# A change to a kernel

A Trainium2 kernel in raw Bass. Each change is traced through the code before it is run; then its result is given, and at the end why.

## The inputs

From the reference program:

~~~python
D_MODEL = 1024
BATCH = 1
SEQ = 512
DEPTH = 4
N_MIXERS = 3
EXPAND = 2
D_INNER = EXPAND * D_MODEL
CONF_KERNEL = 31
SHORT_KERNEL = 3
FOX_HEADS = 16
FOX_HEAD_DIM = D_INNER // FOX_HEADS
Q_BLOCK = 128
NORM_EPS = 1e-6
N_A = (DEPTH + 2) // 3
N_B = (DEPTH + 1) // 3
N_C = DEPTH // 3
DEPTH_2 = 1
HEAD_DIM = 64
N_HEADS_A = 8
N_IDX_HEADS = 8
IDX_DIM = 32
TOPK_TOKENS = 256
N_HEADS_B = 8
N_KV_GROUPS_B = 2
HEADS_PER_GROUP = N_HEADS_B // N_KV_GROUPS_B
CMP_BLOCK = 32
CMP_STRIDE = 16
CMP_HIDDEN = 128
SLC_BLOCK = 64
N_SLC_BLOCKS = 16
WINDOW = 512
FORCED_SCORE = 1.0e4
N_BUCKETS = 32
MAX_DISTANCE = 128
D_FF = 4 * D_MODEL
Q_BLOCK_A = 128
Q_BLOCK_B = 64
EPS = 1e-6
W_QA = N_HEADS_A * HEAD_DIM
W_KA = HEAD_DIM
W_VA = HEAD_DIM
W_QI = N_IDX_HEADS * IDX_DIM
W_KI = IDX_DIM
W_WI = N_IDX_HEADS
W_QB = N_HEADS_B * HEAD_DIM
W_KVB = 6 * N_KV_GROUPS_B * HEAD_DIM
W_GB = 3 * N_HEADS_B
W_GATE = 2 * D_MODEL
_drawn_inputs = setup_inputs
def setup_inputs(seed=0):
    out = dict(first_inputs(seed))
    for name, value in second_inputs(seed + 1).items():
        if name != "x":
            out[name + "_2"] = value
    return out
def setup_inputs(seed=0):
    import zlib
    import numpy as np
    out = dict(_drawn_inputs(seed))
    spreads = {}
    factors = {'a_conv_b': 3.935,
     'a_ln_b': 7.112,
     'b_q_norm': 3.692,
     'b_k_norm': 4.119,
     'norm_mix_2': 5.909,
     'cmp_pe_k_2': 8.0,
     'cmp_pe_v_2': 4.081,
     'norm_mlp_2': 3.504,
     'norm_final_2': 2.719}
    for name, (base, spread) in spreads.items():
        noise = np.random.default_rng([zlib.crc32(name.encode()), seed]).standard_normal(out[name].shape)
        drawn = base * np.exp(spread * noise) if base else spread * noise
        out[name] = __import__('jax').numpy.asarray(drawn.astype(out[name].dtype))
    for name, factor in factors.items():
        out[name] = (out[name] * factor).astype(out[name].dtype)
    return out
~~~

## The kernel

This version passes the check below. Parts that the changes do not touch are left out, as marked.

~~~python
from contextlib import ExitStack
import numpy as np
import concourse.bass as bass
from concourse import mybir
ALU = mybir.AluOpType
ACT = mybir.ActivationFunctionType
F32 = mybir.dt.float32
F32R = mybir.dt.float32r
P = 128
T = 512
NB = T // P
D = 1024
# ... lines 13 to 22 left out
OFF = [0, 128, 384, 768]
class Signal:
    def __init__(self, sem):
        self.sem, self.n, self.at = sem, 0, {}
# ... lines 27 to 29 left out
    def then_inc(self, signal, *key, by=1):
        if self.ins is not None:
            self.ins.then_inc(signal.sem, by)
            return
        assert key not in signal.at, key
        signal.n += by
        signal.at[key] = signal.n
class Engine:
    def __init__(self, e):
        self.e, self.seen = e, {}
    def wait_ge(self, signal, *key):
        if self.e is not None and self.seen.get(signal, 0) < signal.at[key]:
            self.seen[signal] = signal.at[key]
            self.e.wait_ge(signal.sem, signal.at[key])
    def mm(self, o, l, r, first, last):
        return Op(None if self.e is None else self.e.matmul(o, l, r, start=first, stop=last, skip_group_check=True))
    def turn(self, o, i, identity):
        return Op(None if self.e is None else self.e.transpose(o, i, identity))
    def act(self, o, i, f, **kw):
        return Op(None if self.e is None else self.e.activation(o, i, f, **kw))
    def tt(self, o, a, b, op):
        return Op(None if self.e is None else self.e.tensor_tensor(o, a, b, op))
    def ts(self, o, a, s1, s2, op0, op1=None):
        if op1 is None:
            return Op(None if self.e is None else self.e.tensor_scalar(o, a, s1, None, op0))
        return Op(None if self.e is None else self.e.tensor_scalar(o, a, s1, s2, op0, op1))
    def stt(self, o, a, s, b, op0, op1):
        return Op(None if self.e is None else self.e.scalar_tensor_tensor(o, a, s, b, op0, op1))
    def copy(self, o, i):
        return Op(None if self.e is None else self.e.tensor_copy(o, i))
# ... lines 60 to 62 left out
        return Op(None if self.e is None else self.e.affine_select(out=o, in_=o, compare_op=op, fill=fill, base=0, pattern=pattern,
                                                  channel_multiplier=step))
    def reciprocal(self, o, i):
        return Op(None if self.e is None else self.e.reciprocal(o, i))
# ... lines 67 to 76 left out
    def ttr(self, o, a, b, scale, start, op0, op1, acc):
        return Op(None if self.e is None else self.e.tensor_tensor_reduce(o, a, b, scale, start, op0, op1, acc))
    def dma(self, o, i):
        return Op(None if self.e is None else self.e.dma_start(o, i))
def build_program(nc, x, a_norm, a_w_in, a_conv_w, a_conv_b, a_ln_g, a_ln_b, a_w_out, b_norm,
# ... lines 82 to 85 left out
    with ctx:
# ... lines 87 to 94 left out
        WR = sb("WR", 2 * 2048)
# ... lines 96 to 99 left out
        identr = sb("identr", P, F32R)
        caus = sb("caus", P)
        MR = sb("MR", 1280, F32R)
        ident = sb("ident", P)
# ... lines 104 to 111 left out
        HT = sb("HT", 2 * T)
        SQ = sb("SQ", 2 * T)
        DG = sb("DG", 2 * T)
        AR = sb("AR", 21600)
        banks = [ctx.enter_context(nc.psum_tensor(f"ps{i}", [P, T], F32)) for i in range(8)]
        def t3(ap, a):
            return ap.rearrange("p (a b) -> p a b", a=a)
# ... lines 119 to 126 left out
        RB, RB2 = halfs(HT)
        SQS, DGS = halfs(SQ), halfs(DG)
        small_of, small_at = {}, [0]
        def small(n, *key):
            if key not in small_of:
                if small_at[0] + n > 512:
                    small_at[0] = 0
                small_of[key] = SM[:, small_at[0]:small_at[0] + n]
                small_at[0] += n
            return small_of[key]
# ... lines 137 to 146 left out
        for name, _, n in VA_ROWS:
            va[name] = VA[:, NVA:NVA + n]
            NVA += n
        for n, (name, _) in enumerate(VB_ROWS):
# ... lines 151 to 205 left out
        for i in range(8):
            cols(w2in, (2240 + 256 * i, 256), used=(s_g, "gate", 2 * i + 1))
# ... lines 208 to 215 left out
        def chunk_width(i):
            kind, _, what, _ = specs[i]
            if kind == "in":
                return sum(n for _, n in what)
            return sum(n for _, n in what[0]) if kind == "deep" else 512
# ... lines 221 to 231 left out
        w_landed = [sig("w_landed0"), sig("w_landed1")]
        w_hi, w_lo = sig("w_hi"), sig("w_lo")
        def load_chunk(sp, i):
            kind, w, what, _ = specs[i]
            slot = WR[:, (i % 2) * 2048:(i % 2 + 1) * 2048]
# ... lines 237 to 242 stand in the diff
                if kind == "deep":
                    src = src[:, what[1]:what[1] + 4, :]
                o = 0
                for n, (c0, width) in enumerate(runs):
                    sp.dma(dst[:, :, o:o + width], src[:, :, c0:c0 + width]).then_inc(
                        w_landed[i % 2], i, n - len(runs), by=16)
                    o += width
            elif kind == "out":
                sp.dma(slot.rearrange("p (k c) -> p k c", k=2), src[:, what:what + 2, :]).then_inc(
                    w_landed[i % 2], i, -1, by=16)
            else:
                sp.dma(slot.rearrange("p (k c) -> p k c", k=4), src[:, :, what:what + 512]).then_inc(
                    w_landed[i % 2], i, -1, by=16)
        def split_hi(act, i):
            if i < len(specs):
                for n, (r, h) in enumerate(zip(halves(WR, i), halves(WH, i))):
# ... lines 259 to 261 left out
                    act.act(h, r, ACT.Copy).then_inc(w_hi, i, n)
        def split_lo(pool, i):
            if i < len(specs):
                for n, (r, h, l) in enumerate(zip(halves(WR, i), halves(WH, i), halves(WL, i))):
                    pool.wait_ge(w_hi, i, n)
                    pool.tt(l, r, h, ALU.subtract).then_inc(w_lo, i, n)
# ... lines 268 to 270 left out
        def gemm(pe, i, half, o, gen):
            pe.wait_ge(w_lo, i, half)
# ... lines 273 to 279 left out
        def gemm_tokens(pe, i, part, tb, o, gen):
            sl = slice(tb * P, (tb + 1) * P)
            for n in range(2):
                pe.wait_ge(w_lo, i, n)
# ... lines 284 to 292 left out
        def rsqrt_vector(dve, name, src, n, scale):
            v, s, y, a, b, c, r = (small(n, name, i) for i in range(7))
            dve.ts(v, src, scale, EPS, ALU.mult, ALU.add).then_inc(rs_dve, name, "v")
            dve.wait_ge(rs_act, name)
            dve.reciprocal(y, s).then_inc(rs_dve, name, "y")
# ... lines 298 to 422 left out
        def project_tensor(pe, p, first):
            nk, c0 = TILES[p], first
            def add(k, n):
# ... lines 426 to 480 left out
        def setup_sync(sp):
# ... lines 482 to 491 left out
            for j in range(2):
                rows = a_conv_w[j].rearrange("k (t p) -> (k t) p", p=P)
# ... lines 494 to 803 left out
        def conv_scalar(act, j, at):
# ... lines 805 to 814 left out
            for i in at["start"]:
# ... lines 816 to 819 left out
                if POOL_TAPS[i] == PAD:
                    act.act(acc_of(i), U[i][:, PAD:], ACT.Identity, scale=conv_w(j, PAD, i),
                            bias=a_vec("conv_b", j, i)).then_inc(a_prod, j, i, "start")
# ... lines 823 to 1235 left out
        def layer_b_scalar(act):
# ... lines 1237 to 1257 left out
            for h in range(18):
# ... lines 1259 to 1275 left out
                if 1 <= h <= 16:
                    for i in range(NB):
                        act.wait_ge(b_ttr, h - 1, i)
                        act.act(BP[i], BP[i], ACT.Exp, scale=-1.0, bias=small(1, "b_max", h - 1, i),
                                accum_out=small(4, "b_sum", h - 1)[:, i:i + 1]).then_inc(b_exp, h - 1, i)
# ... lines 1281 to 1396 left out
        def layer_c_scalar(act):
            for i in range(KE):
# ... lines 1399 to 1406 left out
                act.act(CY[i], CU[i % 2][:, 2:], ACT.Copy, scale=va["c_conv"][:, 32 + i:33 + i]).then_inc(c_y, i)
# ... lines 1408 to 1426 left out
        s_row, s_tokv, s_gate, s_fix = sig("s_row"), sig("s_tokv"), sig("s_gate"), sig("s_fix")
        s_i, s_relu, s_acc, s_top, s_mask = (sig(n) for n in ("s_i", "s_relu", "s_acc", "s_top", "s_mask"))
        s_w1 = [sig("s_w1k"), sig("s_w1v")]
        s_w2, s_tab = sig("s_w2"), [sig("s_tab_b"), sig("s_tab_a0"), sig("s_tab_a1")]
        s_pe, s_pek, s_c, s_cst, s_gelu, s_ck = (sig(n) for n in ("s_pe", "s_pek", "s_c", "s_cst", "s_gelu", "s_ck"))
        s_cs, s_cp, s_cexp, s_ct, s_cev = (sig(n) for n in ("s_cs", "s_cp", "s_cexp", "s_ct", "s_cev"))
        u_s, u_ttr, u_exp, u_sh, u_t, u_ev = (sig(n) for n in ("u_s", "u_ttr", "u_exp", "u_sh", "u_t", "u_ev"))
        u_w, u_o, s_step = sig("u_w"), sig("u_o"), sig("s_step")
# ... lines 1435 to 1437 left out
        def take(n):
            taken[0] += n
            return ar(taken[0] - n, n)
        BIAS = take(8 * T)
        QA, QB = [take(T) for _ in range(4)], [take(T) for _ in range(4)]
        KA = take(T)
        KS, KW = [take(T) for _ in range(2)], [take(T) for _ in range(2)]
        VAA, VS, VW = take(NB * 64), take(NB * P), take(NB * P)
        S = take(1280)
        PC, PCT = take(NB * 256), take(2 * T)
        CK, CV = take(64), take(P)
        W2K, W2V = take(128), take(64)
# ... lines 1450 to 1457 stand in the diff
        RL = [take(T) for _ in range(2)]
        PES = [take(P) for _ in range(2)]
        W1 = [BIAS[:, i * 2048:(i + 1) * 2048] for i in range(2)]
        KC, VC = PC, PCT
        GT = [ar((16 + n) * T) for n in range(16)]
        MIX = [BIAS[:, n * T:(n + 1) * T] for n in range(8)]
        G3 = G.rearrange("p (b k) -> p k b", b=NB)
# ... lines 1465 to 1489 stand in the diff
                at, pp = IDX.index((i, h)), 32 * (h % 4)
                if at >= 2:
                    pe.wait_ge(s_relu, at - 2)
                else:
                    pe.wait_ge(s_tokv, 2 + at, 4)
                pe.wait_ge(s_row, "qi", h // 4)
                pe.wait_ge(s_row, "ki")
                pe.mm(banks[6 + h % 2][:, 0:n], QI[h // 4][pp:pp + 32, i * P:(i + 1) * P], KI[pp:pp + 32, 0:n],
# ... lines 1498 to 1506 left out
        def index_vector(dve, i, heads):
            n = (i + 1) * P
            acc = S[:, OFF[i]:OFF[i] + n]
            for h in heads:
                at, w = IDX.index((i, h)), WI[:, i * 8 + h:i * 8 + h + 1]
                dve.wait_ge(s_relu, at)
                if h == 0:
                    dve.wait_ge(s_tokv, i, 0)
                    dve.ts(acc, RL[at % 2][:, 0:n], w, None, ALU.mult).then_inc(s_acc, at)
                else:
                    dve.wait_ge(s_acc, at - 1)
                    dve.stt(acc, RL[at % 2][:, 0:n], w, acc, ALU.mult, ALU.add).then_inc(s_acc, at)
        def index_gpsimd(pool, i):
            pool.wait_ge(s_acc, IDX.index((i, 7)))
            a = S[:, OFF[i] + i * P:OFF[i] + (i + 1) * P]
            pool.select(a, ALU.is_ge, -3e38, [[-1, P]], 1).then_inc(s_fix, i)
# ... lines 1523 to 1525 left out
        BEST = best_steps(1, 2) + best_steps(3)
        def best_vector(dve, at, count, end):
            while count and at[0] < end:
                what, i, turn = BEST[at[0]]
                at[0] += 1
                count -= 1
                acc = S[:, OFF[i]:OFF[i] + (i + 1) * P]
                m = M8[:, 16 * i + 8 * (turn % 2):16 * i + 8 * (turn % 2) + 8]
                if what == "max":
                    if turn:
                        dve.wait_ge(s_top, "replace", i, turn - 1)
                    else:
                        dve.wait_ge(s_fix, i)
                    dve.max(m, acc).then_inc(s_top, what, i, turn)
                elif what == "replace":
                    dve.wait_ge(s_top, "max", i, turn)
                    dve.match_replace(acc, m, acc, -3.4e38).then_inc(s_top, what, i, turn)
                else:
                    dve.wait_ge(s_top, "replace", i, 15)
                    dve.ts(MR[:, OFF[i]:OFF[i] + (i + 1) * P], acc, -3.3e38, NEG, ALU.is_gt, ALU.mult).then_inc(
                        s_mask, i)
# ... lines 1547 to 1574 left out
        def compress_rest_scalar(act, n, *dst):
            for at, (g, o) in enumerate(dst):
# ... lines 1577 to 1579 left out
                act.act(o, banks[4][:, g * 31:g * 31 + 31], ACT.Gelu_apprx_tanh, bias=small(1, "cst", n)).then_inc(
                    s_gelu, n, at)
        def compressed_tensor(pe, i):
            pe.wait_ge(s_ck, 1)
            pe.wait_ge(s_row, "qb", 3)
            ncmp = 8 * i + 7
            for h in range(8):
# ... lines 1587 to 1589 left out
                elif h < 2 and i >= 2:
                    pe.wait_ge(s_cp, i - 2, h)
# ... lines 1592 to 1596 left out
        def compressed_vector(dve, i):
            ncmp, pc = 8 * i + 7, compressed_probs(i)
            c0 = 128 * i + 96
            bias = t3(BIAS, 8)[:, :, c0 - 16 * (ncmp - 1):c0 + 1:16][:, :, ::-1]
            mx, sm, rv = (small(8, "cmp", n, i) for n in range(3))
            dve.wait_ge(s_cs, i)
            dve.wait_ge(s_tab[0])
            dve.wait_ge(consts, "s_zero", 2)
            for half in range(2):
                bl = banks[4 + 2 * (i % 2) + half][:, 0:128].rearrange("p (h c) -> p h c", h=4)[:, :, 0:ncmp]
                dve.tt(pc[:, half::2, :], bl, bias[:, half::2, :], ALU.add).then_inc(s_cp, i, half)
            dve.wait_ge(s_cp, i, 1)
            dve.reduce(mx, pc, ALU.max).then_inc(s_cp, i, 2)
            dve.wait_ge(s_cp, i, 2)
            dve.ts(mx, mx, -1e29, None, ALU.max).then_inc(s_cp, i, 3)
            dve.wait_ge(s_cp, i, 3)
            dve.tt(pc, pc, mx.unsqueeze(2).broadcast_to([P, 8, ncmp]), ALU.subtract).then_inc(s_cp, i, 4)
            dve.wait_ge(s_cexp, i)
            dve.reduce(sm, pc, ALU.add).then_inc(s_cp, i, 5)
            dve.wait_ge(s_cp, i, 5)
            dve.ts(sm, sm, 1e-30, None, ALU.max).then_inc(s_cp, i, 6)
            dve.wait_ge(s_cp, i, 6)
            dve.reciprocal(rv, sm).then_inc(s_cp, i, 7)
            dve.wait_ge(s_cp, i, 7)
            dve.wait_ge(s_gate, "g")
            dve.tt(rv, rv, G[:, i * 24:i * 24 + 8], ALU.mult).then_inc(s_cp, i, 8)
            dve.wait_ge(s_cp, i, 8)
            dve.tt(pc, pc, rv.unsqueeze(2).broadcast_to([P, 8, ncmp]), ALU.mult).then_inc(s_cp, i, 9)
        def compressed_scalar(act, i):
            act.wait_ge(s_cp, i, 4)
            act.act(compressed_probs(i), compressed_probs(i), ACT.Exp).then_inc(s_cexp, i)
        def turned_tensor(pe, i):
            b = banks[(2, 3, 6, 7)[i]]
            pe.wait_ge(s_cp, i, 9)
            if i < 2:
                pe.wait_ge(s_row, "kk", i, 3)
            else:
                pe.wait_ge(s_cp, 3, i - 2)
            for g in range(2):
                op = pe.turn(b[:, g * P:(g + 1) * P], PC[:, i * 256 + g * P:i * 256 + (g + 1) * P], ident[:, :])
            op.then_inc(s_ct, i)
        def turned_scalar(act, i):
            act.wait_ge(s_ct, i)
# ... lines 1640 to 1725 stand in the diff
            for half in range(2):
                pe.wait_ge(x_new, 3, half)
                gemm(pe, CS0, half, banks[half][:, :], gen).then_inc(s_g, "qi", half)
            pe.wait_ge(x_new, 3, 4)
            rms_tensor(pe, 4, banks[4], SQUARES[4])
# ... lines 1731 to 1742 left out
            pe.wait_ge(s_row, "ka")
            gemm(pe, C_KV, 0, banks[2][:, :], gen).then_inc(s_g, "kv", 0)
            pe.wait_ge(s_row, "ki")
            gemm(pe, C_KV, 1, banks[3][:, :], gen).then_inc(s_g, "kv", 1)
            index_tensor(pe, 1, range(4))
            pe.wait_ge(s_row, "kv", 0, 3)
# ... lines 1749 to 1751 left out
            pe.wait_ge(s_row, "kv", 1, 3)
# ... lines 1753 to 1755 left out
            pe.wait_ge(s_row, "qi", 0)
# ... lines 1757 to 1759 left out
            pe.wait_ge(s_row, "qi", 1)
# ... lines 1761 to 1763 left out
            pe.wait_ge(s_row, "qb", 0)
# ... lines 1765 to 1768 left out
            pe.mm(banks[4][:, 0:64], W2K, HK, True, True).then_inc(s_c, "k")
            pe.wait_ge(s_cst, 1)
            for g in range(2):
                op = pe.mm(banks[5][:, g * 64:(g + 1) * 64], HV[:, g * 128:(g + 1) * 128], W2V, g == 0, True)
            op.then_inc(s_c, "v")
            index_tensor(pe, 3, range(4, 8))
            pe.wait_ge(s_row, "qb", 1)
            gemm(pe, C_QB + 1, 1, banks[1][:, :], gen).then_inc(s_g, "qb", 3)
            for j in range(2):
                for half in range(2):
                    pe.wait_ge(s_row, "qa" if j else "qb", half if j else 2 + half)
                    gemm(pe, C_QA + j, half, banks[half][:, :], gen).then_inc(s_g, "qa", 2 * j + half)
                    if half == 0:
                        if j:
                            turned_tensor(pe, 0)
# ... lines 1784 to 1820 stand in the diff
                    continue
                wh, wl = halves(WH, i)[half], halves(WL, i)[half]
                pe.wait_ge(w_lo, i, half)
                for k in range(8):
                    pe.mm(o, wh[:, k, :], hs(HH, k), k == 0, False)
                    pe.mm(o, wh[:, k, :], hs(HL, k), False, False)
                    pe.mm(o, wl[:, k, :], hs(HH, k), False, k == 7).then_inc(s_g, *(("step", k) if k < 7 else ("gate", n)))
            for quad in range(2):
                for br in range(2):
                    i = C_BR + 2 * quad + br
                    for n in range(4):
                        half, cc, b = n // 2, (n % 2) * P, banks[4 * br + n][:, :]
                        if quad:
                            pe.wait_ge(s_br_v, 0, br, n)
# ... lines 1835 to 1843 stand in the diff
                            pe.wait_ge(s_olv if s % 2 else s_olp, s)
                            wh, wl = halves(WH, i)[half][:, k, cc:cc + P], halves(WL, i)[half][:, k, cc:cc + P]
                            pe.mm(b, wh, hs(HH, s), k == 0, False)
                            pe.mm(b, wl, hs(HH, s), False, False)
                            op = pe.mm(b, wh, hs(HL, s), False, k == 3)
                        op.then_inc(s_br, quad, br, n)
            project_tensor(pe, 4, FIRST_F - 4)
        def rows_vector(dve, o, b, *key):
            dve.wait_ge(s_g, *GEMM_OF[key])
            dve.wait_ge(rb_made, 4)
            dve.tt(o, b[:, :], RB, ALU.mult).then_inc(s_row, *key)
        GEMM_OF = {("qi", 0): ("qi", 0), ("qi", 1): ("qi", 1), ("ka",): ("ka", 0), ("ki",): ("ka", 1)}
        def keys_vector(dve, half, o, b):
            for g in range(2):
                r = slice(64 * g, 64 * g + 64)
                dve.wait_ge(s_g, "kv", half)
                dve.tt(o[0:64, g * T:(g + 1) * T], b[r, :], RB[r, :], ALU.mult).then_inc(s_row, "kv", half, 2 * g)
                dve.tt(o[64:128, g * T:(g + 1) * T - 1], b[r, 1:T], RB[r, 1:T], ALU.mult).then_inc(
                    s_row, "kv", half, 2 * g + 1)
        def twice_vector(dve, half, o, b):
            for g in range(2):
                r = slice(64 * g, 64 * g + 64)
                for side in range(2):
                    dve.wait_ge(s_g, "kk", half)
                    dve.tt(o[g][64 * side:64 * side + 64, :], b[r, :], RB[r, :], ALU.mult).then_inc(
                        s_row, "kk", half, 2 * g + side)
        def queries_vector(dve, name, n, o):
            dve.wait_ge(s_g, name, n)
            dve.wait_ge(r_sum, 4)
            dve.stt(o, banks[n % 2][:, :], 0.125, RB, ALU.mult, ALU.mult).then_inc(s_row, name, n)
        def second_vector(dve):
# ... lines 1875 to 1880 left out
            for tb in range(NB):
                b, r = banks[4 + tb], RT[:, tb:tb + 1]
                dve.wait_ge(s_tok, 1, tb)
                dve.ts(WI[:, tb * 8:(tb + 1) * 8], b[:, 344:352], r, 8 ** -0.5 * 32 ** -0.5, ALU.mult, ALU.mult).then_inc(
                    s_tokv, tb, 0)
                dve.ts(VS[:, tb * P:(tb + 1) * P], b[:, 0:128], r, None, ALU.mult).then_inc(s_tokv, tb, 1)
                dve.ts(VW[:, tb * P:(tb + 1) * P], b[:, 128:256], r, None, ALU.mult).then_inc(s_tokv, tb, 2)
                dve.ts(G[:, tb * 24:(tb + 1) * 24], b[:, 256:280], r, None, ALU.mult).then_inc(s_tokv, tb, 3)
                dve.ts(VAA[:, tb * 64:(tb + 1) * 64], b[:, 280:344], r, None, ALU.mult).then_inc(s_tokv, tb, 4)
# ... lines 1890 to 1892 left out
            twice_vector(dve, 0, KS, banks[2])
            compress_vector(dve, 0)
            index_vector(dve, 1, range(4, 8))
            twice_vector(dve, 1, KW, banks[3])
            compress_rest_vector(dve, 0)
            index_vector(dve, 2, range(4))
            queries_vector(dve, "qb", 0, QB[0])
            compress_vector(dve, 1)
            index_vector(dve, 2, range(4, 8))
            queries_vector(dve, "qb", 1, QB[1])
            best_vector(dve, at, 6, 66)
            compress_rest_vector(dve, 1)
            index_vector(dve, 3, range(4))
            queries_vector(dve, "qb", 2, QB[2])
            best_vector(dve, at, 8, 66)
            dve.wait_ge(s_c, "k")
            dve.copy(CK, banks[4][:, 0:64]).then_inc(s_ck, 0)
            dve.wait_ge(s_c, "v")
            dve.copy(CV, banks[5][:, 0:128]).then_inc(s_ck, 1)
            index_vector(dve, 3, range(4, 8))
            queries_vector(dve, "qb", 3, QB[3])
            best_vector(dve, at, 8, 66)
            for j in range(2):
                for half in range(2):
                    queries_vector(dve, "qa", 2 * j + half, QA[2 * j + half])
                    best_vector(dve, at, (12, 12, 8, 0)[2 * j + half], len(BEST))
# ... lines 1919 to 1939 stand in the diff
                    for s in range(1, 8, 2):
# ... lines 1941 to 1947 stand in the diff
                    for n in range(4):
                        gt = GT[8 * br + 4 * quad + n]
                        dve.wait_ge(s_br, quad, br, n)
                        dve.wait_ge(s_gs, 8 * br + 4 * quad + n)
                        dve.tt(gt, banks[4 * br + n][:, :], gt, ALU.mult).then_inc(s_br_v, quad, br, n)
# ... lines 1953 to 1956 left out
        def second_scalar(act):
# ... lines 1958 to 1974 left out
            compress_rest_scalar(act, 1, *((g, HV[:, g * 128 + r * 32:g * 128 + r * 32 + 31])
# ... lines 1976 to 1979 left out
            for j in range(2):
                split_hi(act, C_QA + j + 1)
                if j:
                    turned_scalar(act, 0)
# ... lines 1984 to 2015 stand in the diff
            for n in range(4):
                split_hi(act, C_BR + n + 1)
            for k in range(KD):
                act.wait_ge(s_mix, k)
# ... lines 2020 to 2024 left out
        def table_gpsimd(pool, n, h0, first, count):
            src = bass.AP(scratch.tensor, (h0 + first) * NDIST, [[1, P], [NDIST, count], [1, T]])
            pool.wait_ge(bias_out)
            pool.dma(t3(BIAS, 8)[:, first:first + count, :], src).then_inc(s_tab[n], by=16)
        def second_gpsimd(pool):
# ... lines 2030 to 2034 left out
            for n, (w, pe_) in enumerate(((w1_k, pe_k), (w1_v, pe_v))):
                pool.dma(t3(W1[n], 16), w[0].rearrange("(l p) n -> p l n", p=P)).then_inc(s_w1[n], 0, by=16)
# ... lines 2037 to 2041 left out
            pool.memset(HV, 0.0).then_inc(consts, "s_zero", 1)
# ... lines 2043 to 2049 left out
            pool.wait_ge(s_c, 1, "rest")
            table_gpsimd(pool, 0, 8, 0, 8)
            pool.memset(PC, 0.0).then_inc(consts, "s_zero", 2)
            split_lo(pool, C_QB + 2)
            index_gpsimd(pool, 3)
# ... lines 2055 to 2061 stand in the diff
                split_lo(pool, C_GATE + n + 1)
            for s in range(0, 8, 2):
                pool.wait_ge(s_ohi, s)
                pool.tt(hs(HL, s), (QA + QB)[s], hs(HH, s), ALU.subtract).then_inc(s_olp, s)
            for n in range(4):
                split_lo(pool, C_BR + n + 1)
                if n % 2:
                    for m in range(4):
# ... lines 2070 to 2072 left out
                        pool.tt(MIX[k], GT[k], GT[8 + k], ALU.add).then_inc(s_mix, k)
# ... lines 2074 to 2095 left out
        def feed_forward_vector(dve):
            rms_vector(dve, 5, banks[6], 1)
            for n in range(32):
                dve.wait_ge(f_relu, n)
                dve.wait_ge(rb2_made, 5)
                dve.tt(FH[n], FR[n % 2], RB2, ALU.mult).then_inc(f_v, n, 0)
# ... lines 2102 to 2167 left out
        def sync_program(e):
            sp = Engine(e)
# ... lines 2170 to 2223 left out
        def _(eng):
            sync_program(eng)
        @block.tensor
        def _(eng):
            tensor_program(eng)
        @block.vector
        def _(eng):
            vector_program(eng)
        @block.scalar
        def _(eng):
            scalar_program(eng)
        @block.gpsimd
        def _(eng):
# ... lines 2237 to 2241 left out
def kernel(**inputs):
# ... lines 2243 to 2246 left out
    for name in _INS:
        a = np.ascontiguousarray(inputs[name])
        arrays[f"in_{name}"] = a
        args.append(nc.dram_tensor(f"in_{name}", a.shape, mybir.dt.from_np(a.dtype), kind="ExternalInput").ap())
    onehot = np.zeros((33, NDIST), np.float32)
    ends = BUCKET_AT[1:] + [NDIST]
    for n, (first, end) in enumerate(zip(BUCKET_AT, ends)):
# ... lines 2254 to 2256 left out
    args.append(nc.dram_tensor("in_onehot", onehot.shape, mybir.dt.float32, kind="ExternalInput").ap())
    args.append(nc.dram_tensor("out_y", (1, T, D), mybir.dt.float32, kind="ExternalOutput").ap())
# ... lines 2259 to 2261 left out
~~~

## The check

Each version is built for the chip and then run in the instruction-level simulator with its race detector on. The run must end, and the outputs must be finite and agree with the reference within bounds. A version can fail by a data race, a semaphore race, a deadlock, NaN or inf, wrong values, a read of memory that it has not written, or a refusal by the build. The simulator fills memory that was never written with NaN and refuses most reads of bytes that still belong to an earlier tile.

## Change 1, to the kernel above

~~~diff
--- before.py
+++ after.py
@@ -237,6 +237,8 @@
             src = w.rearrange("(k p) n -> p k n", p=P)
             if i >= 2:
                 sp.wait_ge(w_lo, i - 2, len(halves(WR, i - 2)) - 1)
+            if i == C_GATE + 2:
+                sp.wait_ge(u_t, 11, 0, 1)
             if kind in ("in", "deep"):
                 dst = slot.rearrange("p (k c) -> p k c", k=8 if kind == "in" else 4)
                 runs = what if kind == "in" else what[0]
@@ -1450,8 +1452,8 @@
         WI, G = take(NB * 8), take(NB * 24)
         HK, HV, PEK, M8 = take(64), take(256), take(64), take(64)
         over = taken[0]
-        SPT = take(1280)
-        SP = [take((i % 4 + 1) * P) for i in range(12)]
+        SPT = [take(1280) for _ in range(2)]
+        SETS = [[[take((i + 1) * P) for i in range(NB)] for _ in range(2)]]
         taken[0] = over
         QI = [take(T) for _ in range(2)]
         KI = take(T)
@@ -1465,25 +1467,35 @@
         CS0 = FIRST_S
         C_KV, C_KK, C_QB, C_QA, C_GATE, C_BR = CS0 + 4, CS0 + 5, CS0 + 6, CS0 + 8, CS0 + 10, CS0 + 18
         IDX = [(1, h) for h in range(8)] + [(2, h) for h in range(8)] + [(3, h) for h in range(8)]
-        class Unit:
+        def scattered(tile, second):
+            return [tile[:, 896:1024], second, tile[:, 512:896], tile[:, 0:512]]
+        SETS.append([scattered(SQ, RB2[:, 0:256]), scattered(DG, RB2[:, 256:512])])
+        W_FREE = WR[:, (C_GATE % 2) * 2048:(C_GATE % 2) * 2048 + 1280]
+        SETS.append([scattered(PC, HV), [W_FREE[:, OFF[i]:OFF[i] + (i + 1) * P] for i in range(NB)]])
+        T_OFF = [256, 0, 384, 768]
+        class Pair:
             def __init__(self, n):
-                self.n, self.h = n, n // 2 if n < 16 else n - 16
-                self.branch = n % 2 if n < 16 else 2
-                g, self.row = self.h // 4, 64 * (self.h % 2)
-                rows = slice(self.row, self.row + 64)
-                q = (QB if n < 16 else QA)[self.h // 2]
-                self.q = self.out = q[rows, :]
-                self.k = KA[rows, :] if n >= 16 else (KS, KW)[self.branch][g][rows, :]
-                self.gate = G3[:, 8 * (self.branch + 1) + self.h, :] if n < 16 else None
-                self.bias, self.bank = BIAS[:, self.h * T:(self.h + 1) * T], banks[self.h % 2]
+                self.n = n
+                self.pair, self.branch = (n // 2, n % 2) if n < 8 else (n - 8, 2)
+                self.g = self.pair // 2
+                self.q = self.out = (QB if n < 8 else QA)[self.pair]
+                self.k = KA if n >= 8 else (KS, KW)[self.branch][self.g]
+                h = 8 * (self.branch + 1) + 2 * self.pair
+                self.gate = G3[:, h:h + 2, :] if n < 8 else None
+                self.bias = [BIAS[:, (2 * self.pair + e) * T:(2 * self.pair + e + 1) * T] for e in range(2)]
+                self.bank = banks[self.pair % 2]
                 self.first, self.last = self.branch != 1, self.branch != 0
-                self.p = [SP[4 * (n % 3) + i] for i in range(NB)]
+                self.p = SETS[n % 3]
             def v(self, k):
                 if self.branch == 2:
                     return VAA[:, k * 64:(k + 1) * 64]
-                g = self.h // 4
-                return (VS, VW)[self.branch][:, k * P + g * 64:k * P + (g + 1) * 64]
-        UNITS = [Unit(n) for n in range(24)]
+                return (VS, VW)[self.branch][:, k * P + self.g * 64:k * P + (self.g + 1) * 64]
+            def scores(self, i, e):
+                b = ((4, 5), (2, 3))[(self.n + (i == 2)) % 2][e]
+                c = 256 if i == 0 else 0
+                return banks[b][:, c:c + (i + 1) * P]
+        PAIRS = [Pair(n) for n in range(12)]
+        BLOCKS = ((3, 0), (3, 1), (2, 0), (2, 1), (1, 0), (0, 0), (1, 1), (0, 1))
         def index_tensor(pe, i, heads):
             n = (i + 1) * P
             for h in heads:
@@ -1640,86 +1652,105 @@
             act.wait_ge(s_c, 1, "rest")
             act.act(PCT.rearrange("p (g t) -> p g t", g=2)[:, :, i * P:(i + 1) * P],
                     banks[(2, 3, 6, 7)[i]][:, 0:256].rearrange("p (g t) -> p g t", g=2), ACT.Copy).then_inc(s_cev, i)
-        def unit_scores_tensor(pe, u, i):
-            n, b = (i + 1) * P, banks[(4, 5, 2, 3)[i]]
-            if u.n:
-                pe.wait_ge(u_ttr, u.n - 1, i)
-            elif i < 2:
-                pe.wait_ge(s_cp, 2, i)
-            else:
-                pe.wait_ge(s_cev, i - 2)
-            if u.n < 16:
+        def rows_of(e):
+            return slice(64 * e, 64 * e + 64)
+        def pair_scores_tensor(pe, u, i):
+            n = (i + 1) * P
+            for e in range(2):
+                if i == 1:
+                    pe.wait_ge(u_ttr, u.n, 3, e)
+                elif u.n and i:
+                    pe.wait_ge(u_ttr, u.n - 1, 2 if i == 3 else 0, e)
+                elif i:
+                    pe.wait_ge(*((s_cp, 2, e) if i == 3 else (s_cev, e)))
+            if u.n < 8:
                 pe.wait_ge(s_row, "qb", 3)
                 pe.wait_ge(s_row, "kk", 1, 3)
             else:
                 pe.wait_ge(s_row, "qa", 3)
                 pe.wait_ge(s_row, "ka")
-            op = pe.mm(b[:, 0:n], u.q[:, i * P:(i + 1) * P], u.k[:, 0:n], True, u.n < 16 or i == 0)
-            if u.n >= 16 and i:
+            masked = u.n >= 8 and i
+            for e in range(2):
+                op = pe.mm(u.scores(i, e), u.q[rows_of(e), i * P:(i + 1) * P], u.k[rows_of(e), 0:n], True, not masked)
+                if not masked:
+                    op.then_inc(u_s, u.n, i, e)
+            if masked:
                 pe.wait_ge(s_mask, i)
-                op = pe.mm(b[:, 0:n], identr[:, :], MR[:, OFF[i]:OFF[i] + n], False, True)
-            op.then_inc(u_s, u.n, i)
-        def unit_scores_vector(dve, u, i):
+                for e in range(2):
+                    pe.mm(u.scores(i, e), identr[:, :], MR[:, OFF[i]:OFF[i] + n], False, True).then_inc(u_s, u.n, i, e)
+        def pair_scores_vector(dve, u, i, e):
             n = (i + 1) * P
-            dve.wait_ge(u_s, u.n, i)
-            dve.wait_ge(s_tab[0 if u.n < 16 else 1 if u.n < 20 else 2])
+            dve.wait_ge(u_s, u.n, i, e)
+            dve.wait_ge(s_tab[0 if u.n < 8 else 1 if u.n < 10 else 2])
             dve.wait_ge(s_acc, len(IDX) - 1)
             if u.n >= 3:
-                dve.wait_ge(u_t, u.n - 3, i)
-            dve.ttr(u.p[i], banks[(4, 5, 2, 3)[i]][:, 0:n], u.bias[:, 0:n][:, ::-1], -1.0, 3e38, ALU.add, ALU.min,
-                    small(1, "u_max", u.n, i)).then_inc(u_ttr, u.n, i)
-        def unit_scores_scalar(act, u, i):
-            act.wait_ge(u_ttr, u.n, i)
-            act.act(u.p[i], u.p[i], ACT.Exp, scale=-1.0, bias=small(1, "u_max", u.n, i),
-                    accum_out=small(4, "u_sum", u.n)[:, i:i + 1]).then_inc(u_exp, u.n, i)
-        def unit_shares_vector(dve, u):
-            for i in range(NB):
-                dve.wait_ge(u_exp, u.n, i)
-            r = small(4, "u_r", u.n)
-            dve.reciprocal(r, small(4, "u_sum", u.n)).then_inc(u_sh, u.n, "r")
+                dve.wait_ge(u_t, u.n - 3, i, e)
+            elif u.n == 2:
+                dve.wait_ge(s_ct, 3)
+                dve.wait_ge(s_c, "v")
+                dve.wait_ge(w_lo, C_GATE, 1)
+            dve.ttr(u.p[e][i], u.scores(i, e), u.bias[e][:, 0:n][:, ::-1], -1.0, 3e38, ALU.add, ALU.min,
+                    small(1, "u_max", u.n, i, e)).then_inc(u_ttr, u.n, i, e)
+        def pair_scores_scalar(act, u, i, e):
+            act.wait_ge(u_ttr, u.n, i, e)
+            act.act(u.p[e][i], u.p[e][i], ACT.Exp, scale=-1.0, bias=small(1, "u_max", u.n, i, e),
+                    accum_out=small(8, "u_sum", u.n)[:, 4 * e + i:4 * e + i + 1]).then_inc(u_exp, u.n, i, e)
+        def pair_shares_vector(dve, u):
+            for i, e in BLOCKS:
+                dve.wait_ge(u_exp, u.n, i, e)
+            r = small(8, "u_r", u.n)
+            dve.reciprocal(r, small(8, "u_sum", u.n)).then_inc(u_sh, u.n, "r")
             dve.wait_ge(u_sh, u.n, "r")
             if u.gate is not None:
                 dve.wait_ge(s_gate, "g")
-                dve.tt(r, r, u.gate, ALU.mult).then_inc(u_sh, u.n, "g")
+                dve.tt(t3(r, 2), t3(r, 2), u.gate, ALU.mult).then_inc(u_sh, u.n, "g")
                 dve.wait_ge(u_sh, u.n, "g")
-            for i in range(NB):
-                dve.ts(u.p[i], u.p[i], r[:, i:i + 1], None, ALU.mult).then_inc(u_sh, u.n, i)
-        def unit_turn_tensor(pe, u, i):
-            pe.wait_ge(u_sh, u.n, i)
-            if i >= 2:
-                pe.wait_ge(u_ev, u.n, i - 2)
-            elif u.n:
-                pe.wait_ge(u_ev, u.n - 1, i + 2)
-            else:
-                pe.wait_ge(s_cev, i + 2)
-            for k in range(i + 1):
-                op = pe.turn(banks[6 + i % 2][:, k * P:(k + 1) * P], u.p[i][:, k * P:(k + 1) * P], ident[:, :])
-            op.then_inc(u_t, u.n, i)
-        def unit_turn_scalar(act, u, i):
-            n = (i + 1) * P
-            act.wait_ge(u_t, u.n, i)
+            for i, e in BLOCKS:
+                dve.ts(u.p[e][i], u.p[e][i], r[:, 4 * e + i:4 * e + i + 1], None, ALU.mult).then_inc(u_sh, u.n, i, e)
+        def pair_turn_tensor(pe, u, i):
+            for e in range(2):
+                if i < 3:
+                    pe.wait_ge(u_ev, u.n, i + 1, e)
+                elif u.n:
+                    pe.wait_ge(u_ev, u.n - 1, 1, e)
+                else:
+                    pe.wait_ge(s_cev, e + 2)
+                for m in (1, 0) if i == 1 else (i,):
+                    pe.wait_ge(u_sh, u.n, m, e)
+                    for k in range(m + 1):
+                        c = (256 if m == 0 else 0) + k * P
+                        op = pe.turn(banks[6 + e][:, c:c + P], u.p[e][m][:, k * P:(k + 1) * P], ident[:, :])
+                    op.then_inc(u_t, u.n, m, e)
+        def pair_turn_scalar(act, u, i, e):
+            n = 384 if i == 1 else (i + 1) * P
+            act.wait_ge(u_t, u.n, i if i > 1 else 0, e)
             if u.n:
-                act.wait_ge(u_w, u.n - 1, 3)
-            act.act(SPT[:, OFF[i]:OFF[i] + n], banks[6 + i % 2][:, 0:n], ACT.Copy).then_inc(u_ev, u.n, i)
-        def unit_weigh_tensor(pe, u, i):
-            o = u.bank[u.row:u.row + 64, i * P:(i + 1) * P]
-            if i == 0 and u.first:
+                act.wait_ge(u_w, u.n - 1, i)
+            act.act(SPT[e][:, T_OFF[i]:T_OFF[i] + n], banks[6 + e][:, 0:n], ACT.Copy).then_inc(u_ev, u.n, i, e)
+        def pair_weigh_tensor(pe, u, i):
+            if i == 3 and u.first:
                 if u.n < 4:
-                    pe.wait_ge(s_row, "qa", 2 + u.n // 2)
+                    pe.wait_ge(s_row, "qa", 2 + u.pair)
                 else:
-                    pe.wait_ge(u_o, u.n - 3 if u.n < 16 else 2 * u.n - 19 if u.n < 18 else u.n - 2)
-            pe.wait_ge(u_ev, u.n, i)
-            if u.branch == 0:
-                r, g = 32 * (u.h % 4), u.h // 4
-                pe.wait_ge(s_ck, 1)
-                for n in range(NB):
-                    pe.wait_ge(s_cev, n)
-                pe.mm(o, CV[r:r + 32, g * 64:(g + 1) * 64], PCT[r:r + 32, g * T + i * P:g * T + (i + 1) * P], i == 0, False)
+                    pe.wait_ge(u_o, u.n - 3 if u.n < 9 else 7 if u.n == 9 else u.n - 2)
+            for e in range(2):
+                pe.wait_ge(u_ev, u.n, i, e)
             for tb in range(NB):
                 pe.wait_ge(s_tokv, tb, 4)
-            for k in range(i + 1):
-                op = pe.mm(o, u.v(k), SPT[:, OFF[i] + k * P:OFF[i] + (k + 1) * P],
-                           u.branch == 2 and i == 0 and k == 0, k == i)
+            for m in (1, 0) if i == 1 else (i,):
+                o = [u.bank[rows_of(e), m * P:(m + 1) * P] for e in range(2)]
+                if u.branch == 0:
+                    pe.wait_ge(s_ck, 1)
+                    for n in range(NB):
+                        pe.wait_ge(s_cev, n)
+                    for e in range(2):
+                        r = 32 * ((2 * u.pair + e) % 4)
+                        pe.mm(o[e], CV[r:r + 32, u.g * 64:(u.g + 1) * 64],
+                              PCT[r:r + 32, u.g * T + m * P:u.g * T + (m + 1) * P], m == 3, False)
+                for k in range(m + 1):
+                    for e in range(2):
+                        op = pe.mm(o[e], u.v(k), SPT[e][:, T_OFF[m] + k * P:T_OFF[m] + (k + 1) * P],
+                                   u.branch == 2 and m == 3 and k == 0, k == m)
             op.then_inc(u_w, u.n, i)
         def second_tensor(pe):
             gen = 4
@@ -1784,37 +1815,33 @@
                             turned_tensor(pe, 1)
                         compressed_tensor(pe, 2 * j)
                         compressed_tensor(pe, 2 * j + 1)
-            for n in range(26):
-                u, w = UNITS[n] if n < 24 else None, UNITS[n - 2] if n >= 2 else None
+            for n in range(14):
+                u, w = PAIRS[n] if n < 12 else None, PAIRS[n - 2] if n >= 2 else None
                 if n == 1:
                     turned_tensor(pe, 2)
                     turned_tensor(pe, 3)
                 if w:
-                    unit_turn_tensor(pe, w, 0)
-                    unit_turn_tensor(pe, w, 1)
+                    pair_turn_tensor(pe, w, 3)
                 if u:
-                    unit_scores_tensor(pe, u, 3)
+                    pair_scores_tensor(pe, u, 3)
+                    pair_scores_tensor(pe, u, 2)
                 if w:
-                    unit_weigh_tensor(pe, w, 0)
-                    unit_turn_tensor(pe, w, 2)
-                    unit_weigh_tensor(pe, w, 1)
+                    pair_weigh_tensor(pe, w, 3)
+                    pair_turn_tensor(pe, w, 2)
                 if u:
-                    unit_scores_tensor(pe, u, 2)
+                    pair_scores_tensor(pe, u, 1)
+                    pair_scores_tensor(pe, u, 0)
                 if w:
-                    unit_turn_tensor(pe, w, 3)
-                if u:
-                    unit_scores_tensor(pe, u, 1)
-                    unit_scores_tensor(pe, u, 0)
-                if w:
-                    unit_weigh_tensor(pe, w, 2)
-                    unit_weigh_tensor(pe, w, 3)
+                    pair_weigh_tensor(pe, w, 2)
+                    pair_turn_tensor(pe, w, 1)
+                    pair_weigh_tensor(pe, w, 1)
             for n in range(16):
                 if n >= 4:
                     pe.wait_ge(s_gq, n - 4)
                 elif n < 2:
-                    pe.wait_ge(u_o, 22 + n)
+                    pe.wait_ge(u_o, 10 + n)
                 else:
-                    pe.wait_ge(u_ttr, 23, n)
+                    pe.wait_ge(u_ttr, 11, 0, n - 2)
                 i, half, o = C_GATE + n // 2, n % 2, banks[n % 4][:, :]
                 if n < 15:
                     gemm(pe, i, half, o, gen).then_inc(s_g, "gate", n)
@@ -1835,9 +1862,9 @@
                         elif br == 0:
                             pe.wait_ge(s_gq, 12 + n)
                         elif n < 2:
-                            pe.wait_ge(u_ttr, 23, n)
+                            pe.wait_ge(u_ttr, 11, 2, n)
                         else:
-                            pe.wait_ge(u_ev, 23, n)
+                            pe.wait_ge(u_ev, 11, 1, n - 2)
                         pe.wait_ge(w_lo, i, half)
                         for k in range(4):
                             s = br * 4 + k
@@ -1919,21 +1946,24 @@
                     if half == 0:
                         compressed_vector(dve, 2 * j)
                         compressed_vector(dve, 2 * j + 1)
-            for n in range(26):
-                if n == 16:
+            for n in range(14):
+                if n == 8:
                     best_vector(dve, at, len(BEST), len(BEST))
-                if 1 <= n <= 24:
-                    unit_shares_vector(dve, UNITS[n - 1])
-                if n < 24:
-                    small(4, "u_sum", n)
-                    for i in (3, 2, 1, 0):
-                        unit_scores_vector(dve, UNITS[n], i)
-                        if i < 2:
-                            best_vector(dve, at, 2, len(BEST))
-                if n >= 2 and UNITS[n - 2].last:
-                    u = UNITS[n - 2]
-                    dve.wait_ge(u_w, u.n, 3)
-                    dve.copy(u.out, u.bank[u.row:u.row + 64, :]).then_inc(u_o, u.n)
+                if n < 12:
+                    small(8, "u_sum", n)
+                    for i, e in BLOCKS[:4]:
+                        pair_scores_vector(dve, PAIRS[n], i, e)
+                    best_vector(dve, at, 4, len(BEST))
+                if 1 <= n <= 12:
+                    pair_shares_vector(dve, PAIRS[n - 1])
+                if n < 12:
+                    for i, e in BLOCKS[4:]:
+                        pair_scores_vector(dve, PAIRS[n], i, e)
+                    best_vector(dve, at, 4, len(BEST))
+                if n >= 2 and PAIRS[n - 2].last:
+                    u = PAIRS[n - 2]
+                    dve.wait_ge(u_w, u.n, 1)
+                    dve.copy(u.out, u.bank[:, :]).then_inc(u_o, u.n)
             for n in range(16):
                 dve.wait_ge(s_g, "gate", n)
                 if n == 15:
@@ -1941,7 +1971,7 @@
                         dve.wait_ge(s_ohi, s)
                         dve.tt(hs(HL, s), (QA + QB)[s], hs(HH, s), ALU.subtract).then_inc(s_olv, s)
                 else:
-                    dve.wait_ge(u_w, 23, 3)
+                    dve.wait_ge(u_w, 11, 1)
                 dve.tt(GT[n], banks[n % 4][:, :], RB, ALU.mult).then_inc(s_gq, n)
             for quad in range(2):
                 for br in range(2):
@@ -1984,32 +2014,26 @@
                     turned_scalar(act, 1)
                 compressed_scalar(act, 2 * j)
                 compressed_scalar(act, 2 * j + 1)
-            for n in range(26):
-                u, w = UNITS[n] if n < 24 else None, UNITS[n - 2] if n >= 2 else None
+            for n in range(14):
+                u, w = PAIRS[n] if n < 12 else None, PAIRS[n - 2] if n >= 2 else None
                 if n == 1:
                     turned_scalar(act, 2)
                     turned_scalar(act, 3)
-                if w:
-                    unit_turn_scalar(act, w, 0)
-                    unit_turn_scalar(act, w, 1)
-                if u:
-                    unit_scores_scalar(act, u, 3)
-                if w:
-                    unit_turn_scalar(act, w, 2)
-                if u:
-                    unit_scores_scalar(act, u, 2)
-                if w:
-                    unit_turn_scalar(act, w, 3)
-                if u:
-                    unit_scores_scalar(act, u, 1)
-                    unit_scores_scalar(act, u, 0)
+                for i in (3, 2, 1):
+                    if w:
+                        for e in range(2):
+                            pair_turn_scalar(act, w, i, e)
+                    if u:
+                        for m, e in BLOCKS:
+                            if m == i or m == 0 and i == 1:
+                                pair_scores_scalar(act, u, m, e)
             for n in range(16):
                 if n % 2 == 0:
                     split_hi(act, C_GATE + n // 2 + 1)
                 if n == 15:
                     for s in range(8):
                         act.wait_ge(s_g, *(("step", s) if s < 7 else ("gate", 15)))
-                        act.wait_ge(u_o, 16 + 2 * s + 1 if s < 4 else 4 * (s - 4) + 3)
+                        act.wait_ge(u_o, 8 + s if s < 4 else 2 * (s - 4) + 1)
                         act.act(hs(HH, s), (QA + QB)[s], ACT.Copy).then_inc(s_ohi, s)
                 act.wait_ge(s_gq, n)
                 act.act(GT[n], GT[n], ACT.Sigmoid).then_inc(s_gs, n)
@@ -2055,7 +2079,7 @@
             split_lo(pool, C_QA + 1)
             split_lo(pool, C_QA + 2)
             for n in range(2):
-                pool.wait_ge(u_ttr, 7 + 8 * n, 0)
+                pool.wait_ge(u_ttr, 3 + 4 * n, 0, 1)
                 pool.wait_ge(s_cp, 3, 1)
                 table_gpsimd(pool, 1 + n, 0, 4 * n, 4)
             for n in range(8):
~~~

### Trace

1. Hunks in order.
 - `load_chunk`: chunk `C_GATE + 2` also waits `u_t(11,0,1)`.
 - Arena: `SPT` becomes two tiles of 1280, and the three SP sets become one `SETS[0]` of 2x1280.
 - `SETS[1]` lies in SQ, DG and RB2. `SETS[2]` lies in PC, HV and a WR slot.
 - `Unit` (24) becomes `Pair` (12). Scores go to banks 4,5 or 2,3, with blocks 1 and 0 sharing a bank.
 - Scores, exp, shares, turn and weigh are rewritten with an `e` key. Turns use banks 6+e, weighs use banks 0/1.
 - The loops shrink from 26 to 14 trips. Waits on `u_o`, `u_ttr`, `u_ev`, `u_w` are renumbered, and so are the gpsimd table waits.

2. Space. Old overlay: 1280 + 3*1280 = 5120. New: 2*1280 + 2*1280 = 5120. The printed takes up to `over` sum to 16320, so the end is 21440 of 21600. It fits.

3. Overlay life. QI, KI and RL occupy the first 2560 columns, now under `SPT`, and PES lies under `SETS[0]`. `SPT` is written by ACT after `u_t`, which follows `u_sh`, which follows a ttr guarded by `dve.wait_ge(s_acc, len(IDX) - 1)`. The index matmuls and relus precede that. For PES, DVE has already waited `s_c "k"` and `"v"`. Both are closed.

4. SETS[1], pair 1. `scattered(SQ, RB2[:, 0:256])` has widths 128, 256, 384 and 512, as indexed. DVE has already waited `rb_made 4` and `r_sum 4`. Printed code reads RB2 only in the feed-forward after `rb2_made 5`. The users of DG are left out, so they are not judged. The later pairs 4, 7 and 10 wait `u_t(n-3,i,e)`.

5. SETS[2], pair 2. PC was last read by `turned_tensor(3)`, which increments `s_ct 3`, and that is waited. HV was last read by the CV matmul, and `s_c "v"` is waited. The WR slot `C_GATE % 2` was last read by both splits of chunk C_GATE, and `w_lo(C_GATE,1)` is waited. Could the next DMA overwrite live probabilities? Pair 11 uses set 2 (11%3=2). The tensor order is e=0: m1, m0, then e=1: m1, m0, so `u_t(11,0,1)` is the last increment and `sp.wait_ge(u_t, 11, 0, 1)` closes it. Could that DMA wait starve attention? Attention needs no chunk past C_GATE, whose hi split is `split_hi(act, C_QA + j + 1)` at j=1 and whose lo split precedes the table waits. It does not, by the printed lines.

6. Score banks. Pair 0: i=3 in 4,5; i=2 in 2,3; i=1 and 0 in 4,5 at columns 0:256 and 256:384. Pair 1: i=3 in 2,3, after `u_ttr(0,2,e)`; i=2 in 4,5, after `u_ttr(0,0,e)`. DVE reads (1,e) before (0,e), so that count covers both. i=1 waits `u_ttr(n,3,e)`. At n=0, i=3 waits `s_cp(2,e)` for banks 4,5 and i=2 waits `s_cev(e)` for the turned banks 2,3. All match.

7. Blocks 1 and 0 in one bank. The start of block 0 clears the bank's bits, but block 1, its mask matmul included, is already issued, so no sum is lost. Can DVE read (1,0) while TensorE writes (0,0)? DVE waits only `u_s(n,1,0)`, while the write of (0,0) comes two matmuls later with no wait between. The columns are disjoint, but bank and quadrants are the same. The Trainium skill's PSUM page calls simultaneous access of that kind a collision. No semaphore orders the pair.

8. How near in time? At n=0, TensorE needs `u_ttr(0,3,1)` to issue all of blocks 1 and 0. DVE then still does ttr (2,0), (2,1) and up to four best steps, and at later n also the shares of the previous pair. Four short matmuls (six when masked) finish well before that unless weigh or turn delays them. In trip n=5, weigh(3,3) and turn(3,2) stand before scores(5,1). Turn waits `u_sh` from the prior trip and weigh waits `u_ev`, so delay is modest. Overlap in time is unlikely, but the missing order stands. No byte is shared.

9. Turns. i=3 waits `u_ev(n-1,1,e)`, or at n=0 `s_cev(e+2)` for banks 6,7. i=2 and i=1 wait `u_ev(n,i+1,e)`. ACT at i=1 waits `u_t(n,0,e)`, which is after m=1 and m=0. It copies 384 columns to `T_OFF[1]=0`, so m=1 sits at 0:256 and m=0 at 256:384 = `T_OFF[0]`. i=2 is 384:768, i=3 is 768:1280. Overwriting SPT waits `u_w(n-1,i)`. This is exact.

10. Weigh. Each head writes partitions 64e..64e+63 of `u.bank`. The start flag is on m=3, the first issued, and it clears only that head's quadrants; later m overwrite on clear bits. Branch 1 continues without start. The K=32 matmuls of e=0 and e=1 use different row tiles in different quadrants, and the measured collision needs the same quadrant. Bank reuse: n=4 waits u_o(1), n=6 u_o(3), n=8 u_o(5), n=9 u_o(7), n=10 u_o(8), n=11 u_o(9). Each is the previous holder of bank `pair%2`.

11. Values. KS, KW and KA serve both 64-row halves, as before. `r` is laid out 4e+i; `t3(r,2)` is [P,2,4], matching `G3[:, h:h+2, :]`. The `u_sum` columns 4e+i are allocated eight wide before use. Small columns per pair are 24, equal to two old units of 12. CV rows 32*((2*pair+e)%4) are the old ones. Each output copy covers both halves, after `u_w(n,1)`.

12. Cycle hunt, trip n. DVE ttr(3), ttr(2) need scores 3 and 2, which need only trip n-1. Scores 1 need ttr(n,3). Shares(n-1) need exps of trip n-1. ACT's turn(w,1) needs TensorE's turn 1, which needs `u_ev(w,2)`; ACT reaches that after exp(n,3). Masks: best steps finish before trip 8. Trips 12 and 13 have u=None, guarded everywhere. No cycle.

13. Tail. Gate n=0,1 wait u_o(10), u_o(11) for banks 0,1. n=2,3 wait u_ttr(11,0,e) for banks 2,3. Branch banks 4,5 wait u_ttr(11,2,e), where (11+1)%2=0 gives (4,5). Banks 6,7 wait u_ev(11,1,e). GT covers arena 8192:16384, and its DVE writes wait `u_w(11,1)`. HH sources: QA[s] from u_o(8+s), QB[s-4] from u_o(2(s-4)+1). Tables: `u_ttr(3,0,1)` and `u_ttr(7,0,1)` follow the last reads of heads 0-3 and 4-7.

14. Weighing. Buffers, counts and numbering hold. The riskiest new memory access is the WR slot, closed by `sp.wait_ge(u_t, 11, 0, 1)`. The one open place is step 7: a same-bank write and read with disjoint columns, unordered but far apart in time. A bank-aware order check would report it as a race; a check by bytes or by actual overlap would not. The forecast leans to a pass, with the bank conflict as the main alternative.

Verdict before the run: it passes the check (chance of passing: 66 in 100).

### Result

The version failed with a data race.

~~~text
PsumBankConflict: PSUM bank conflict (core 0): DVE READ(ps4) and the earlier PE WRITE(ps4) both use PSUM bank 4, partitions 0-31, and nothing orders them: the earlier instruction is PE instruction #8354 and engine DVE is only synchronized with PE instructions through #8352.
Prior Instruction I-10058 :  PE Matmult out=[dt.float32@ps4_set+256:[[512, 128], [1, 128]]] in=[dt.float32@AR_set+8704:[[21600, 64], [1, 128]], dt.float32@AR_set+6144:[[21600, 64], [1, 128]]] start_tensor_calc=True stop_tensor_calc=True tile_size=(64, 128) tile_position=(0, 0)  update:S[u_s]++1
Current Instruction I-17395 : DVE TENSOR_TENSOR_REDUCE_ADD_MIN wait:S[u_s]>=5 out=[dt.float32@AR_set+19008:[[21600, 128], [1, 256]], dt.float32@SM_set+474:[[512, 128], [1, 1]]] in=[dt.float32@ps4_set:[[512, 128], [1, 256]], dt.float32@AR_set+255:[[21600, 128], [-1, 256]], 300000000000000000000000000000000000000, -1] isa_opcode=174 verify=True op_name=TENSOR_TENSOR_REDUCE_ADD_MIN rd1_en=True subdim=0 shape=CustomDveShape.TTSS imm2=0.0 row=1 perf_max=0 stateful=False 
~~~

## Trying a fix

Step 7 found this fault. For pair 0, `S[u_s]>=5` is block (1,0), PE #8352; PE #8354 at `ps4_set+256` is block (0,0), count 7. Bank 4 needs both blocks' writes finished before DVE's first read, and likewise for `e` = 1.

~~~diff
--- before.py
+++ after.py
@@ -1681,5 +1681,5 @@
         def pair_scores_vector(dve, u, i, e):
             n = (i + 1) * P
-            dve.wait_ge(u_s, u.n, i, e)
+            dve.wait_ge(u_s, u.n, i if i > 1 else 0, e)
             dve.wait_ge(s_tab[0 if u.n < 8 else 1 if u.n < 10 else 2])
             dve.wait_ge(s_acc, len(IDX) - 1)
~~~

Blocks 1 and 0 of each head now wait for block 0's increment, 7 or 8 in pair 0, so no score write to the bank remains. TensorE issues block 0 straight after block 1 with no further wait, so no cycle arises. No count or space changes. The main risk is a hidden fault in left-out users of SQ, DG or RB2, or in a later bank handover; these look closed. Chance of passing: 84 in 100.

The patched version passed the check.

The run confirms that the added order clears the reported conflict and shows no second fault; the patched version was not run on a chip. The patch cures the fault for both heads and all pairs. It gives up the overlap of DVE's block 1 reads with TensorE's block 0 writes. Because `u_s` is one count in issue order, the read of (1,0) now also waits for the write of (1,1) in the other bank. The forecast's "these look closed" partly rests on left-out users of `SQ`, `DG` and `RB2`, so it is a guess there.

## Why change 1 failed

The deciding rule comes from the message and from the Trainium skill's PSUM page: order goes by bank and quadrant, not by address. The next scores in each bank wait for `u_ttr`, so with the patch the order is complete both ways.

A chip can be harmed: the page says that overlapping accesses raise `PSUM_COLLISION` and mostly give readers wrong data. Whether this pair overlaps in time was not run.

The old kernel kept the blocks apart with `banks[(4, 5, 2, 3)[i]]`.

The trace in hindsight. Step 7 found the exact pair and wrote "No semaphore orders the pair". Step 8 then discounted it with "Overlap in time is unlikely", and step 14 leaned to a pass on "unordered but far apart in time". Step 8 took it as likely that DVE comes late and let that stand in for a wait. The printed wait releases DVE at the completion of block (1,0), so a DVE that is already waiting can read while the next matmuls run. In the middle trips `pair_weigh_tensor(pe, w, 3)` and `pair_turn_tensor(pe, w, 2)` stand before these scores and can hold TensorE back, as step 8 itself noted, which would favour this. The message speaks of order ("nothing orders them"), not of overlap in time.

Step 6's "All match" covered reuse after a read but not a write behind a pending one. Bank 5 had the same gap in pair 0: block (1,1) waits for 6, the earlier wait for (0,0) reaches 7, and (0,1) is 8. The recounted space sum and bank-reuse numbers hold, and the patched version passed with them unchanged.

To carry over. When a change packs two matmul results into one PSUM bank, check that every read by another engine is ordered against every matmul write to the same bank and quadrant. Either the reader waits for the write, as in the patch, or the later write waits for the reader. Disjoint columns or an expected gap in time do not replace that order.
